# A change to a kernel

A Trainium2 kernel in raw Bass. Each change is traced through the code before it is run; then its result is given, and at the end why.

## The inputs

From the reference program:

~~~python
D_MODEL = 1024
BATCH = 1
SEQ = 512
DEPTH = 2
CHUNK = 64
Q_BLOCK = 128
A_HEADS = 8
A_HEAD_DIM = 64
A_WIDTH = A_HEADS * A_HEAD_DIM
IDX_HEADS = 8
IDX_DIM = 64
TOPK_MAX = 256
B_HEADS = 8
B_Q_LORA = 384
B_KV_LORA = 256
B_NOPE = 64
B_ROPE = 32
B_QK = B_NOPE + B_ROPE
B_V = 64
B_WIDTH = B_HEADS * B_V
ROPE_BASE = 10000.0
REL_BUCKETS = 32
REL_MAX_DIST = 128
D_FF = 2816
CONV_W = 3
EPS = 1e-6
IN_SIZES = (A_WIDTH, A_WIDTH, A_WIDTH,
            IDX_HEADS * IDX_DIM, IDX_DIM, IDX_HEADS,
            B_Q_LORA, B_KV_LORA, B_ROPE,
            D_MODEL, D_MODEL)
IN_COLS = 3 * A_WIDTH + IDX_HEADS * IDX_DIM + IDX_DIM + IDX_HEADS + B_Q_LORA + B_KV_LORA + B_ROPE + 2 * D_MODEL
DEPTH_2 = 1
HEAD_DIM = 64
DIL_PATTERNS = ((128, 1), (512, 4), (2048, 16))
DIL_BLOCK = 128
B_KV_HEADS = 2
B_GROUP = B_HEADS // B_KV_HEADS
CMP_LEN = 32
CMP_STRIDE = 16
CMP_HIDDEN = 128
SEL_BLOCK = 64
SEL_TOPN = 16
SEL_Q_CHUNK = 64
CMP_OVERLAP = (1.0, 2.0, 2.0, 2.0, 1.0)
WIN_LEN = 512
def setup_inputs(seed=0):
    out = dict(first_inputs(seed))
    for name, value in second_inputs(seed + 1).items():
        if name != "x":
            out[name + "_2"] = value
    return out
def setup_inputs(seed=0):
    import zlib
    import numpy as np
    out = dict(_drawn_inputs(seed))
    spreads = {}
    factors = {'rel_bias': 4.186,
     'norm_mix': 2.941,
     'a_q_norm': 8.0,
     'a_k_norm': 8.0,
     'b_cq_norm': 8.0,
     'b_ckv_norm': 8.0,
     'b_q_norm': 8.0,
     'b_k_norm': 8.0,
     'b_gate': 8.0,
     'conv_b': 4.359,
     'norm1_g_2': 8.0,
     'rel_bias_2': 5.532,
     'cmp_k_b1_2': 23.528,
     'cmp_v_b1_2': 64.0,
     'norm2_g_2': 4.819,
     'norm_f_g_2': 7.439}
    for name, (base, spread) in spreads.items():
        noise = np.random.default_rng([zlib.crc32(name.encode()), seed]).standard_normal(out[name].shape)
        drawn = base * np.exp(spread * noise) if base else spread * noise
        out[name] = jnp.asarray(drawn.astype(out[name].dtype))
    for name, factor in factors.items():
        out[name] = (out[name] * factor).astype(out[name].dtype)
    return out
~~~

## The kernel

This version passes the check below. Parts that the changes do not touch are left out, as marked.

~~~python
from contextlib import ExitStack
import numpy as np
import concourse.bass as bass
from concourse import mybir
F32 = mybir.dt.float32
F32R = mybir.dt.float32r
ALU = mybir.AluOpType
ACT = mybir.ActivationFunctionType
P = 128
S = 512
D = 1024
DC = D // P
LAYERS = 2
HEADS = 8
HD = 64
TOPK = 128
QL, KVL = 384, 256
QLC, KVLC = QL // P, KVL // P
QK, ROPE = 96, 32
FF = 2816
FC = FF // P
QB = S // P
NCMP = S // 16 - 1
# ... lines 24 to 26 left out
XPARTS = 4
BIG = 1e30
TAKEN, CLOSED = -3e38, -2e38
WT = 8
RING = 4
SPLIT = 2
HALVES = ((0, 12), (12, 10))
ARENA = 62
WIN = 2 * P * 2 + P
# ... lines 36 to 55 left out
C_ID = 0
# ... lines 57 to 59 left out
C_BOTH = C_QUAD + 34
C_VALID = C_BOTH + 34
# ... lines 62 to 64 left out
C_SIN = C_COS + S
C_CMP = C_SIN + S
C_N = C_CMP + QB * 32
# ... lines 68 to 76 stand in the diff
BESIDE_INDEX = [("cq", 0), ("cq", 1), ("cq", 2), ("ckv", 0), ("ckv", 1), ("qa", 0), ("qa", 1), ("qa", 2), ("qa", 3)]
INDEX_COUNT = (4, 4, 2, 2, 2, 2, 2, 3, 3)
# ... lines 79 to 93 left out
def plan_first():
# ... lines 95 to 104 left out
    for j in range(DC):
        projections, gates = [(("pb", j), "v"), (("pa", j), "v")], [(("gb", j), "a"), (("ga", j), "a")]
        t += gates + projections if j else projections + gates
    t += [(("out", j), "v") for j in range(DC)]
    for part, (first, n) in enumerate(HALVES):
        t += [(("up", j), "v") for j in range(2 * first, 2 * (first + n))]
        t += [(("down", part, j), "v") for j in range(DC)]
    return t
def plan_second():
# ... lines 114 to 120 stand in the diff
    for part, (first, n) in enumerate(HALVES):
        for j in range(first, first + n):
            t += [(("gate", j), "a"), (("upp", j), "v")]
        t += [(("down", part, j), "v") for j in range(DC)]
# ... lines 125 to 137 stand in the diff
MIX, FFN = 0, 1
class Norms:
# ... lines 140 to 166 left out
        self.tiles = len(tiles)
        self.count = count
        self.turns = len(items)
# ... lines 170 to 183 left out
    def wait_done(self, eng, L, key):
        eng.wait_ge(self.tile_done, L * self.tiles + self.index[key] + 1)
    def wait_taken(self, eng, L, key):
        who, c = self.release[self.index[key]]
        eng.wait_ge(self.taken[who], L * self.count[who] + c)
def cols(ap, first, n=1):
    return ap[:, first:first + n]
def two_blocks_kernel(nc, x_t, stream, w1, w2, par1, par2, consts, rows32, rows8, tables, spread, out_t, rows, scratch):
    with ExitStack() as ctx:
        def sb(name, shape, dt=F32):
            return ctx.enter_context(nc.sbuf_tensor(name, shape, dt))
        def sem(name):
            return ctx.enter_context(nc.semaphore(name))
# ... lines 197 to 200 left out
        cst = sb("cst", [P, C_N])
# ... lines 202 to 208 left out
        work = sb("work", [P, 6, S])
        small = sb("small", [P, 128])
# ... lines 211 to 216 left out
        turn = [ctx.enter_context(nc.psum_tensor(f"turned{i}", [P, S], F32)) for i in range(2)]
        stat = [ctx.enter_context(nc.psum_tensor(f"stat{i}", [P, S], F32)) for i in range(2)]
        def chunks(first, n):
            return arena[:, first:first + n, :]
        def parts(hi, lo, step=1):
            def at(k, cols=slice(0, S), rows=slice(0, P)):
# ... lines 223 to 226 left out
        h_mix = parts(24, 54)
        qn, qr, kn, kr = chunks(16, 4), chunks(20, 2), chunks(32, 4), chunks(22, 2)
        turned1 = chunks(54, 2 * SLOTS)
        strips = chunks(24, 8)
# ... lines 231 to 235 left out
        sel = chunks(50, 3)
# ... lines 237 to 244 left out
        aq, ak, av, bq = chunks(0, 4), chunks(4, 4), chunks(8, 4), chunks(12, 4)
        blocks_hi, blocks_lo = (arena_r[:, c:c + 4, :].rearrange("p c (k m) -> p (c k) m", m=P) for c in (32, 36))
# ... lines 247 to 253 stand in the diff
        strips_b = chunks(32, 8)
        y_2 = parts(lambda k: 12 + k if k < 4 else k, lambda k: 54 + k if k < 4 else k - 4)
# ... lines 256 to 260 left out
        ident = cols(cst, C_ID, P)
# ... lines 262 to 266 left out
        negmax, rsum, rinv = small[:, 32:40], small[:, 40:48], small[:, 48:56]
        top8 = small[:, 56:64]
        A = Section(sem, "one_", LAYERS, plan_first(), ITEMS_1)
        B = Section(sem, "two_", 1, plan_second(), ITEMS_2)
        norms = Norms(sem)
        landed = [sem(f"weights_landed{i}") for i in range(RING)]
# ... lines 273 to 284 left out
        strips_last_in = sem("strips_last_in")
# ... lines 286 to 300 left out
        hidden_done = sem("hidden_done")
        hidden_copied = sem("hidden_copied")
# ... lines 303 to 308 stand in the diff
        row_square = sem("row_square")
        row_used = sem("row_used")
# ... lines 311 to 331 left out
        gelu_done = sem("gelu_done")
        gates_ready = sem("gates_ready")
# ... lines 334 to 340 left out
        def prob(n, width):
            n %= PROBS
            return work[:, n, 0:width] if n < 6 else sq[:, n - 6, 0:width]
        def block_bank(n):
            return (turn + stat)[n]
        def latent_bank(name, k):
            return (stat[1] if k % 2 == 0 else turn[1 if name == "cq" else 0])[:, :]
        def plain(eng):
            eng.sem_inc(waited, 1)
# ... lines 350 to 381 left out
        def _(pe):
            state = {"block": 0, "begin": False}
            def matmul(out, lhs, rhs, start, stop, **kw):
                for n, (l, r) in enumerate(((lhs[1], rhs[0]), (lhs[0], rhs[1]), (lhs[0], rhs[0]))):
                    ins = pe.matmul(out, l, r, start=start and n == 0, stop=stop and n == 2, **kw)
                    if state["begin"]:
                        ins.then_inc(weights_begun, 1)
                        state["begin"] = False
                return ins
            def stage(sec, L, tiles, base):
                def weight(i=None, per=0, wide=1):
                    b = state["block"]
                    state["block"] += wide
                    n, at = b // WT, slice(b % WT * P, (b % WT + wide) * P)
                    if b % WT == 0:
                        value = L * tiles + (base + n + 1)
                        if i is not None:
                            value = value + i * per
                        pe.wait_ge(weights_split, value)
                        state["begin"] = True
                    return w_hi[:, n % SPLIT, at], w_lo[:, n % SPLIT, at]
# ... lines 403 to 408 left out
                def linear(key, rhs, nk, m=P, ready=None, signal=h_ready, after={}):
                    ps = bank(key)
                    for k in range(nk):
                        w = weight()
                        if ready is not None:
                            pe.wait_ge(signal, ready + (k + 1))
                        ins = matmul(ps[0:m, :], (w[0][:, 0:m], w[1][:, 0:m]), rhs(k), start=(k == 0), stop=(k == nk - 1))
                        if k == nk - 1:
                            ins.then_inc(sec.tile_done, 1)
                        if k in after:
                            after[k]()
# ... lines 420 to 474 left out
                def spread_rows(key, norm):
# ... lines 476 to 483 left out
                    for rows, start in ((rows_hi, True), (rows_lo, False)):
                        g = slice(64 * c, 64 * c + 64) if kind in ("qr", "kr") else slice(32 * c, 32 * c + 4)
                        at = dict(ka=P, kn=P, qr=2 * P, kr=3 * P).get(kind, 0)
                        ins = pe.matmul(out[:, :], spread_r[g, at:at + P], rows[g, :], start=start, stop=not start)
# ... lines 488 to 494 stand in the diff
                            beside[i]()
                        if i < sec.pairs:
                            pair = items[2 * i:2 * i + 2]
                            banks = [bank(("score",) + item) for item in pair]
                            score(banks, pair)
                        if LAG_TURN <= i < sec.pairs + LAG_TURN:
                            for n in (2 * (i - LAG_TURN), 2 * (i - LAG_TURN) + 1):
                                pe.wait_ge(sec.prob_odd if n % 2 else sec.prob_even, L * sec.pairs + n // 2 + 1)
                                if n >= 2:
                                    pe.wait_ge(sec.turn_taken, L * sec.turns + n - 1)
# ... lines 505 to 509 left out
                        if i >= LAG_PV:
                            m = i - LAG_PV
                            pair = items[2 * m:2 * m + 2]
                            _, _, b = pair[0]
                            if ready is not None:
                                ready(m)
# ... lines 516 to 528 stand in the diff
                def linear_tiles(key, rhs, nk, ready=None, signal=None):
                    linear_pair((key(0), key(1)), rhs, nk, ready=ready, signal=signal)
# ... lines 531 to 539 left out
            with pe.Fori(0, LAYERS) as L:
                state["block"] = 0
                weight, bank, lines, token_major, norm_sum, attention, linear_tiles, sums = stage(A, L, W1_TILES, 0)
                linear, linear_pair = lines
# ... lines 544 to 610 left out
                def last_keys():
                    head_sums("ka", 0, 0, False, True)
                    spread_b(3)()
# ... lines 614 to 624 left out
                    def products():
                        if b == 0:
                            spread_a(3)()
                            value_weights.extend(weight(wide=4) for _ in range(KVLC))
                        ps = bank(("vb", b))
                        for k in range(KVLC):
                            ins = matmul(ps[:, :], ckv(k, slice(b * P, (b + 1) * P)), value_weights[k], start=(k == 0),
                                         stop=(k == KVLC - 1))
                        ins.then_inc(A.tile_done, 1)
                        if b == LAG_TURN - 1:
                            spreads_over()
# ... lines 636 to 691 left out
                    n0 = A.tile_no(("up", 2 * first))
# ... lines 693 to 709 left out
                    linear_tiles(lambda j: ("down", part, j), parts(*hid), n, L * FC + first, hid_done)
# ... lines 711 to 716 left out
            linear, linear_pair = lines
            linear_pair((("aq", 0), ("aq", 1)), h_mix, DC, ready=LAYERS * 5 * DC,
                        beside={2: lambda: norm_sum(LAYERS, MIX)}, used=True)
# ... lines 720 to 725 left out
            def hidden_steps(first, last):
                for k in range(first, last):
                    pe.wait_ge(w1_ready, k // 2 + 1)
                    at = slice(k % 2 * 2 * P, k % 2 * 2 * P + 2 * P)
# ... lines 730 to 733 left out
            def hidden_over():
                pe.wait_ge(hidden_copied, 1)
                plain(pe)
                pe.transpose(turn[0][:, 0:P], work[:, 0, 0:P], ident).then_inc(hidden_turned, 1)
            def compressed():
                pe.wait_ge(w1_ready, 9)
                pe.wait_ge(gelu_done, 1)
# ... lines 741 to 747 stand in the diff
            hidden_steps(0, 6)
            linear(("bq", 1), h_mix, DC)
            hidden_steps(6, 16)
# ... lines 751 to 762 stand in the diff
                for e in range(2):
                    r = slice(e * HD, e * HD + HD)
                    if kind == "A":
                        if (h, b, e) == (0, 0, 0):
                            B.wait_taken(pe, 0, ("av", QB - 1))
# ... lines 768 to 777 stand in the diff
                                        start=True, stop=True)
                    ins.then_inc(B.tile_done, 1)
            def values2(item, k):
                kind, h, b = item
# ... lines 782 to 792 stand in the diff
                v0, a0, at = B.release[n0 + 1][1] - 1, B.release[n0][1] - 1, state["block"]
                pe.wait_ge(B.taken["v"], v0)
                if part == 0:
                    linear_pair((("gate", 0), ("upp", 0)), h_ffn, DC, ready=LAYERS * 5 * DC + 2 * DC,
                                beside={2: lambda: norm_sum(LAYERS, FFN)}, used=True)
# ... lines 798 to 811 left out
                linear_tiles(lambda j: ("down", part, j), parts(*hid), n, LAYERS * FC + first, hid_done)
            norm_sum(LAYERS + 1, MIX)
        @block.scalar
        def _(act):
# ... lines 816 to 820 left out
            def load_strips(dst, t, signal):
                act.wait_ge(rows_out, 16 * (t + 1))
                row = P * (WIN - 1)
                src = bass.AP(tensor=scratch.tensor, offset=t * HEADS * row + P - 1,
                              ap=[[WIN - 2, P], [row, HEADS], [1, S]])
                act.dma_start(dst[:, :, :], src).then_inc(signal, 16)
# ... lines 827 to 859 left out
            def norm_upper(base, dst, used=None, last=None):
                for k in range(DC):
# ... lines 862 to 867 left out
                    act.activation(dst(k)[0], turn[k % 2][:, :], ACT.Copy).then_inc(normed_hi, 1)
            def p1col(L, c):
                return p1[:, bass.ds(L * PC_N + c, 1)]
            def take(sec, L, key, dst, rows=P):
                act.activation(dst, psum[sec.tile_no(key) % 4][0:rows, :], ACT.Copy).then_inc(sec.taken["a"], 1)
            def attention(sec, L, turned, width, beside={}):
                items = sec.items
                for n in range(len(items) + 2 * LAG_TURN):
                    if n in beside:
                        beside[n]()
                    if n < len(items):
                        sec.wait_taken(act, L, ("score",) + items[n])
                        w = width(items[n])
                        act.activation(prob(n, w), prob(n, w), ACT.Exp, scale=-1.0,
                                       bias=negmax[:, n % 8:n % 8 + 1], accum_out=rsum[:, n % 8:n % 8 + 1])\
                           .then_inc(sec.exp_done, 1)
                    if n >= 2 * LAG_TURN:
                        m = n - 2 * LAG_TURN
                        kind, h, b = items[m]
# ... lines 887 to 894 stand in the diff
                if k % (DC // XPARTS) == 0:
                    act.wait_ge(load_x[k // (DC // XPARTS)], 16)
# ... lines 897 to 900 left out
            with act.Fori(0, LAYERS) as L:
# ... lines 902 to 909 left out
                norm_upper(L * 3 * DC, h_mix, L * 2 * (DC - 1), lambda: A.wait_done(act, L, ("qi", 1)))
# ... lines 911 to 915 left out
                act.activation(ki[HD:P, 0, :], both[HD:P, :], ACT.Copy).then_inc(A.taken["a"], 1)
# ... lines 917 to 978 left out
                    n0 = A.tile_no(("up", 2 * first))
# ... lines 980 to 1017 left out
            for n in range(8):
# ... lines 1019 to 1022 left out
                act.activation(turn[n % 2][:, :], w1_in[:, n, :], ACT.Copy).then_inc(w1_upper, 1)
# ... lines 1024 to 1027 left out
            act.activation(turn[0][:, 0:P + HD], w2_in, ACT.Copy).then_inc(w1_upper, 1)
            repeat_rows(act, 1)
            repeat_rows(act, 2)
            B.wait_taken(act, 0, ("v2", QB - 1))
            act.activation(arena[:, 46, 0:QB * 24], arena[:, 46, 0:QB * 24], ACT.Sigmoid).then_inc(gates_ready, 1)
# ... lines 1033 to 1036 left out
            load_strips(strips_b, 2, strips_branch_in)
            act.wait_ge(gelu_arg, 1)
# ... lines 1039 to 1049 stand in the diff
                square(LAYERS, FFN, k)
            root(LAYERS, FFN)
# ... lines 1052 to 1055 left out
            for part, (first, n) in enumerate(HALVES):
                n0 = B.tile_no(("gate", first))
                with act.Fori(0, n // 2) as i:
                    for s in (0, 2):
                        act.wait_ge(B.tile_done, i * 4 + (n0 + s + 1))
                        act.activation(work[:, s, :], psum[(n0 + s) % 4][:, :], ACT.Silu).then_inc(B.taken["a"], 1)
                    act.wait_ge(hid_done, i * 2 + (LAYERS * FC + first + 2))
            for k in range(DC):
                B.wait_taken(act, 0, ("down", 1, k))
# ... lines 1065 to 1067 left out
        def _(dve):
# ... lines 1069 to 1073 left out
            def split(src, dst):
                dve.tensor_copy(dst[0], src)
                dve.drain()
                return dve.tensor_tensor(dst[1], src, dst[0].bitcast(F32), ALU.subtract)
# ... lines 1078 to 1139 left out
            def norm_input(base, gain, scale, dst, pair=None, keep=newton[:, :], pair_at=3):
                for k in range(DC + 1):
                    if k < DC:
                        if k >= 2:
                            dve.drain()
                        dve.scalar_tensor_tensor(out=turn[k % 2][:, :], in0=x[:, k, :], scalar=gain(k), in1=scale,
                                                 op0=ALU.mult, op1=ALU.mult).then_inc(normed, 1)
                    if k >= 1:
                        hi, lo = dst(k - 1)
                        dve.wait_ge(normed_hi, base + k)
                        dve.tensor_tensor(lo, turn[(k - 1) % 2][:, :], hi.bitcast(F32), ALU.subtract).then_inc(h_ready, 1)
                    if k == pair_at and pair is not None:
                        dve.tensor_copy(keep, scale)
                        dve.drain()
                        pair(keep)
            def attention(sec, L, bias, width, gate, target, beside):
                items, group = sec.items, 0
                for i in range(sec.pairs + LAG_PV):
                    beside(i)
                    if i < sec.pairs:
                        for n in (2 * i, 2 * i + 1):
                            ps = tile(sec, L, ("score",) + items[n])
                            if n >= PROBS:
                                dve.wait_ge(sec.turn_done, L * len(items) + n - PROBS + 1)
                            w, c, masks = width(items[n]), n % 8, bias(items[n])
                            plain(dve)
                            took(dve.tensor_tensor_reduce(prob(n, w), ps[:, 0:w], masks, 1.0, 3e38,
                                                          ALU.add, ALU.min, negmax[:, c:c + 1]), sec)
# ... lines 1168 to 1181 stand in the diff
                        part, column = prob(n, width(items[n])), rinv[:, n % 8:n % 8 + 1]
                        scale = gate(items[n])
                        dve.tensor_scalar(part, part, column, scale, ALU.mult,
                                          ALU.bypass if scale is None else ALU.mult).then_inc(sec.prob_odd, 1)
                    if i >= LAG_PV and closes(items[2 * (i - LAG_PV)]):
                        m = i - LAG_PV
                        kind, h, _ = items[2 * m]
                        dve.wait_ge(sec.pv_done, L * sec.pairs + m + 1)
                        split(stat[group % 2][:, :], target(kind, h // 2)).then_inc(sec.pv_taken, 1)
                        group += 1
# ... lines 1192 to 1346 left out
                    n0 = A.tile_no(("up", 2 * first))
# ... lines 1348 to 1374 left out
                    ps = tile(B, 0, ("aq", c))[:, :]
# ... lines 1376 to 1405 left out
            def scaled_queries(name, dst, first, last):
                for c in range(first, last):
                    took(dve.tensor_scalar(dst[:, c, :], tile(B, 0, (name, c))[:, :], -HD ** -0.5, None, ALU.mult), B)
# ... lines 1409 to 1415 left out
            for n in range(9):
# ... lines 1417 to 1419 left out
                dve.tensor_tensor(lower_part, raw, upper_part.bitcast(F32), ALU.subtract).then_inc(w1_ready, 1)
            for b in range(QB):
                ps = tile(B, 0, ("v2", b))
# ... lines 1423 to 1431 left out
            dve.drain()
            dve.tensor_tensor(t, u, u, ALU.mult)
            dve.drain()
            dve.tensor_scalar(t, t, 0.044715, 1.0, ALU.mult, ALU.add)
            dve.drain()
            dve.tensor_tensor(t, t, u, ALU.mult).then_inc(gelu_arg, 1)
            dve.wait_ge(gelu_tanh, 1)
            dve.tensor_scalar(th, th, 1.0, 0.5, ALU.add, ALU.mult)
# ... lines 1440 to 1456 stand in the diff
                if kind == "A":
                    return None
                at = 3 * h + ("cmp", "sel", "win").index(kind)
                return gates[:, b, at:at + 1]
            def strips_landed(i):
                if i == 0:
# ... lines 1463 to 1470 stand in the diff
            norm_input(LAYERS * 3 * DC + DC, lambda k: cols(p2, P2_N2 + k), scale, h_ffn,
                       lambda kept: scale_pair(B, 0, (("gate", 0), ("upp", 0)), kept))
            for part, (first, n) in enumerate(HALVES):
                n0 = B.tile_no(("gate", first))
                a0 = B.release[n0][1] - 1
                with dve.Fori(0, n // 2) as i:
                    for s in (1, 3):
# ... lines 1478 to 1481 left out
                        dve.drain()
                        split(t, [arena_r[:, bass.ds(i * 2 + (h + s // 2), 1), :] for h in hid]).then_inc(hid_done, 1)
                residual(B, 0, lambda j: ("down", part, j), (LAYERS + 1, MIX) if part == 1 else None)
            dve.drain()
            last = inverse_root(LAYERS + 1, MIX)
# ... lines 1487 to 1491 left out
        def _(pool):
            whole, values = (WT, P), (WT // 4, V2)
# ... lines 1494 to 1497 left out
            def split_upper(number, s, arrived, begun=None, used=whole):
                pool.wait_ge(landed[s], arrived)
                pool.wait_ge(weights_begun, (number if begun is None else begun) + 1)
                plain(pool)
                n, width = used
                pool.tensor_tensor(blocks_of(w_hi[:, s % SPLIT, :], used), blocks_of(ring[:, s, :], used),
                                   cols(cst, C_ONE).unsqueeze(1).to_broadcast([P, n, width]), ALU.mult)\
                    .then_inc(weights_hi, 1)
            def split_lower(number, s, used=whole):
                pool.wait_ge(weights_hi, number + 1)
                pool.tensor_tensor(blocks_of(w_lo[:, s % SPLIT, :], used), blocks_of(ring[:, s, :], used),
                                   blocks_of(w_hi[:, s % SPLIT, :].bitcast(F32), used), ALU.subtract)\
                    .then_inc(weights_split, 1)
# ... lines 1511 to 1513 left out
            def group(number, turn):
                for s in range(RING):
                    split_tile(number + s, s, turn * 16 + 16)
            def normalise(sec, L, n, gate):
# ... lines 1518 to 1524 stand in the diff
            pads = W1_BLOCKS["pad"] // WT
            early, go_on = before // RING * RING, before + pads
            assert go_on % RING == RING - SPLIT
            pool.wait_ge(load_first, 16)
            with pool.Fori(0, LAYERS) as L:
# ... lines 1530 to 1540 left out
                pool.memset(maskb[0:64, S - 64:S], BIG).then_inc(maskb_ready, 1)
                pool.wait_ge(weights_split, L * W1_TILES + before)
                for n in range(before, go_on):
                    pool.wait_ge(landed[n % RING], place(n)[2])
                    pool.sem_inc(weights_hi, 1)
                    pool.sem_inc(weights_split, 1)
                for n in range(0, A.turns, 2):
# ... lines 1548 to 1551 left out
                    if n == A.turns // 4 + 2:
                        pool.wait_ge(strips_in, L * 16 + 16)
                        plain(pool)
                        pool.memset(strips[0:64, :, S - 64:S], BIG).then_inc(strips_ready, 1)
                    normalise(A, L, n, None)
# ... lines 1557 to 1563 stand in the diff
                    used[first + n] = values if k == "v2" else whole
                at += blocks
            for n in range(first, ready):
# ... lines 1567 to 1583 stand in the diff
def _bucket_one(rel):
    nb, exact = 16, 8
# ... lines 1586 to 1594 left out
def _constants():
# ... lines 1596 to 1610 left out
            c[r:r + 16, C_COS:C_COS + S] = np.cos(ang)
            c[r:r + 16, C_SIN:C_SIN + S] = np.sin(ang)
# ... lines 1613 to 1618 stand in the diff
    dist = S - 1 - np.arange(WIN)
    onehot = np.zeros((32, 2 * WIN), np.float32)
# ... lines 1621 to 1637 left out
def _blocks(w, order="col", width=P):
    k = w.shape[0] // P
    n = -(-w.shape[1] // width)
    out = np.zeros((n, k, P, P), w.dtype)
    for j in range(n):
        part = w[:, j * width:(j + 1) * width]
        out[j, :, :, :part.shape[1]] = part.reshape(k, P, part.shape[1])
    if order == "row":
        out = out.transpose(1, 0, 2, 3)
    return out.reshape(n * k, P, P)
def _paired(blocks, k):
    first = blocks[:2 * k].reshape(2, k, P, P).transpose(1, 0, 2, 3).reshape(-1, P, P)
# ... lines 1650 to 1654 left out
        gates = np.concatenate([gb_j, ga_j])
# ... lines 1656 to 1659 left out
    for at, n in HALVES:
        c = slice(at * P, (at + n) * P)
        pair = [_blocks(w[:, c]).reshape(n, DC, 1, P, P) for w in (first, second)]
# ... lines 1663 to 1667 left out
    first = np.stack([a[k][0].reshape(16, P, P) for k in ("cmp_k_w1_2", "cmp_v_w1_2")], axis=1)
# ... lines 1669 to 1672 left out
def _stream(a):
    parts = []
    for l in range(LAYERS):
# ... lines 1676 to 1683 left out
        turned, straight = _blocks(uq[:, :, HD:].reshape(QL, -1)), _blocks(uq[:, :, :HD].reshape(QL, -1))
# ... lines 1685 to 1690 left out
        up = a["w_up"][l]
# ... lines 1692 to 1694 left out
    aq, ak, av, bq, kc, vc, ksl, vsl, kw, vw, gl = np.split(z, np.cumsum(sizes)[:-1], axis=1)
    parts += [_paired(_blocks(aq[:, :2 * P]), DC), _paired(_blocks(np.concatenate([kc, vc], axis=1)), DC)]
# ... lines 1697 to 1703 stand in the diff
    b = np.concatenate(parts)
    assert b.shape[0] == WT * (LAYERS * W1_TILES + W2_TILES)
    return np.ascontiguousarray(b.reshape(-1, WT, P, P).transpose(0, 2, 1, 3)).reshape(-1, P, WT * P)
def _parameters(a):
    p = np.zeros((P, LAYERS, PC_N), np.float32)
    for l in range(LAYERS):
# ... lines 1710 to 1715 left out
        for gain, plain, turned in ((a["b_q_norm"][l], PC_BQ, PC_BQR), (a["b_k_norm"][l], PC_BK, PC_BKR)):
            q[:, plain], q[:, turned] = np.tile(gain[:HD], 2), np.tile(gain[HD:], 4)
# ... lines 1718 to 1752 left out
    rows = nc.dram_tensor("bias_kept", (3 * HEADS, WIN), F32, kind="Internal").ap()
# ... lines 1754 to 1757 left out
~~~

## The check

Each version is built for the chip and then run in the instruction-level simulator with its race detector on. The run must end, and the outputs must be finite and agree with the reference within bounds. A version can fail by a data race, a semaphore race, a deadlock, NaN or inf, wrong values, a read of memory that it has not written, or a refusal by the build. The simulator fills memory that was never written with NaN and refuses most reads of bytes that still belong to an earlier tile.

## Change 1, to the kernel above

~~~diff
--- before.py
+++ after.py
@@ -68,9 +68,9 @@
 W1_BLOCKS = dict(qi=32, misc=8, cq=24, ckv=16, qa=32, uqr=6, uqn=12, kn=8, fill=6, ka=32, va=32, vb=8, pad=24, merge=192,
                  out=64, up=352, down=176)
 W1_TILES = sum(W1_BLOCKS.values()) // WT
-W2_BLOCKS = dict(aq0=16, kc=8, vc=8, ksl=8, kw=8, bq0=8, v2=32, bq=24, aq=16, ak=32, av=32, out=64, up=352, down=176,
+W2_BLOCKS = dict(aq0=16, kc=8, vc=8, ksl=8, kw=8, bq0=8, v2=32, bq=24, aq=16, ak=24, av=32, ak3=8, out=64, up=352, down=176,
                  pad=16)
-BEFORE_ATTENTION_2 = ("aq0", "kc", "vc", "ksl", "kw", "bq0", "v2", "bq", "aq", "ak", "av")
+BEFORE_ATTENTION_2 = ("aq0", "kc", "vc", "ksl", "kw", "bq0", "v2", "bq", "aq", "ak", "av", "ak3")
 W2_TILES = sum(W2_BLOCKS.values()) // WT
 assert W1_TILES % RING == 0 and W2_TILES % RING == 0
 INDEX = [(b, h) for b in range(1, QB) for h in range(HEADS)]
@@ -114,7 +114,7 @@
     t = [(("aq", c), "v") for c in range(2)]
     t += [((name,), "v") for name in ("kc", "vc", "ksl", "kw")] + [(("bq", 0), "v")]
     t += [(("v2", b), "v") for b in range(QB)] + [(("bq", c), "v") for c in range(1, 4)]
-    t += [(("aq", c), "v") for c in range(2, 4)] + [(("ak", c), "v") for c in range(4)]
+    t += [(("aq", c), "v") for c in range(2, 4)] + [(("ak", c), "v") for c in range(3)]
     t += [(("av", b), "v") for b in range(QB)]
     t += attention_tiles(ITEMS_2)
     t += [(("out", j), "v") for j in range(DC)]
@@ -125,13 +125,13 @@
     return t
 LAG_TURN, LAG_PV, SLOTS, PROBS = 3, 4, 4, 8
 ITEMS_1 = [(k, 2 * c + e, b) for k in "ba" for c in range(HEADS // 2) for b in range(QB) for e in range(2)]
-ITEMS_2 = [(k, 2 * c + e, b) for c in range(HEADS // 2) for k in ("cmp", "sel", "win") for b in range(QB)
+ITEMS_2 = [(k, 2 * c + e, b) for c in range(HEADS // 2) for k in ("sel", "win") for b in range(QB)
            for e in range(2)]
 ITEMS_2 += [("A", 2 * c + e, b) for c in range(HEADS // 2) for b in range(QB) for e in range(2)]
 def opens(item):
-    return item[2] == 0 and item[0] not in ("sel", "win")
+    return item[2] == 0 and item[0] != "win"
 def closes(item):
-    return item[2] == QB - 1 and item[0] not in ("cmp", "sel")
+    return item[2] == QB - 1 and item[0] != "sel"
 def attention_tiles(items):
     return [(("score",) + item, "v") for item in items]
 NORMS = 2 * LAYERS + 3
@@ -247,7 +247,7 @@
         gelu = parts(40, 41)
         w1_in, w1_hi, w1_lo = arena[:, 16:24, :], arena_r[:, 4:12, :], arena_r[:, 16:24, :]
         w2_in, w2_hi, w2_lo = arena[:, 42, 0:P + HD], arena_r[:, 43, 0:P + HD], arena_r[:, 42, 0:P + HD]
-        k_cmp, v_cmp = chunks(44, 1), chunks(45, 1)
+        k_cmp, v_cmp, cmp_turned = chunks(44, 1), chunks(45, 1), chunks(40, 2)
         gates = arena[:, 46, 0:QB * 24].rearrange("p (b n) -> p b n", n=24)
         ksl, kw, v2 = chunks(47, 2), chunks(49, 2), chunks(51, 2)
         turned2 = chunks(16, 2 * SLOTS)
@@ -303,6 +303,14 @@
         hidden_turned = sem("hidden_turned")
         compressed_done = sem("compressed_done")
         compressed_copied = sem("compressed_copied")
+        cmp_score = sem("cmp_score")
+        cmp_masked = sem("cmp_masked")
+        cmp_exp = sem("cmp_exp")
+        cmp_prob = sem("cmp_prob")
+        cmp_turn = sem("cmp_turn")
+        cmp_taken = sem("cmp_taken")
+        keys_done = sem("keys_done")
+        keys_taken = sem("keys_taken")
         selected = sem("selected")
         rope_raw = sem("rope_raw")
         rope_ready = sem("rope_ready")
@@ -488,7 +496,7 @@
                     ins.then_inc(spread_done, 1)
                 def row_sums():
                     return latent_sums, head_sums, rope_sums, spread_rows
-                def attention(score, values, turned, keys, beside={}, ready=None):
+                def attention(score, values, turned, keys, beside={}, ready=None, opening=None):
                     items, group = sec.items, 0
                     for i in range(sec.pairs + LAG_PV):
                         if i in beside:
@@ -516,13 +524,14 @@
                             pe.wait_ge(sec.turn_taken, L * sec.turns + 2 * m + 2)
                             if opens(pair[0]) and group >= 2:
                                 pe.wait_ge(sec.pv_taken, L * sec.groups + group - 1)
+                            opened = opens(pair[0]) and opening is not None and opening(stat[group % 2], pair)
                             nk, width = keys(pair[0])
                             for k in range(nk):
                                 for e in range(2):
                                     ins = pe.matmul(stat[group % 2][e * HD:(e + 1) * HD, b * P:(b + 1) * P],
                                                     values(pair[e], k),
                                                     turned[0:width, 2 * (m % SLOTS) + e, k * P:(k + 1) * P],
-                                                    start=(opens(pair[0]) and k == 0),
+                                                    start=(opens(pair[0]) and not opened and k == 0),
                                                     stop=(closes(pair[0]) and k == nk - 1), skip_group_check=True)
                             ins.then_inc(sec.pv_done, 1)
                             group += closes(pair[0])
@@ -741,7 +750,7 @@
                 matmul(turn[1][:, 0:64], (w2_hi[:, 0:P], w2_lo[:, 0:P]), gelu(0, slice(0, 64)), start=True, stop=True,
                        skip_group_check=True)
                 for g in range(2):
-                    ins = matmul(turn[1][0:32, 64 + g * HD:64 + (g + 1) * HD], gelu(0, slice(64 + g * 32, 96 + g * 32)),
+                    ins = matmul(turn[1][:, 64 + g * HD:64 + (g + 1) * HD], gelu(0, slice(64 + g * P, 64 + g * P + P)),
                                  (w2_hi[:, P:P + HD], w2_lo[:, P:P + HD]), start=True, stop=True, skip_group_check=True)
                 ins.then_inc(compressed_done, 1)
             pe.wait_ge(blocks_ready, 4)
@@ -751,12 +760,59 @@
             linear(("bq", 2), h_mix, DC, after={3: hidden_over})
             linear(("bq", 3), h_mix, DC)
             linear(("aq", 2), h_mix, DC, after={1: compressed})
-            linear(("aq", 3), h_mix, DC)
-            for c in range(4):
-                linear(("ak", c), h_mix, DC)
+            def compare(b):
+                def scores():
+                    if b == 0:
+                        B.wait_taken(pe, 0, ("bq", 3))
+                        pe.wait_ge(compressed_copied, 1)
+                        plain(pe)
+                    if b >= 2:
+                        pe.wait_ge(cmp_masked, b - 1)
+                        plain(pe)
+                    for h in range(HEADS):
+                        r, at = slice(h % 2 * HD, h % 2 * HD + HD), slice(h // 2 * 32, h // 2 * 32 + 32)
+                        ins = pe.matmul(block_bank(2 * (b % 2) + h % 2)[:, at], bq[r, h // 2, b * P:(b + 1) * P],
+                                        k_cmp[r, 0, h // 4 * 32:h // 4 * 32 + 32], start=True, stop=True,
+                                        skip_group_check=True)
+                        if h >= HEADS - 2:
+                            ins.then_inc(cmp_score, 1)
+                return scores
+            def turn_compared(b):
+                def turns():
+                    pe.wait_ge(cmp_masked, QB)
+                    pe.wait_ge(cmp_prob, b + 1)
+                    plain(pe)
+                    for g in range(2):
+                        ins = pe.transpose(block_bank(b)[:, g * P:(g + 1) * P], work[:, b, g * P:(g + 1) * P], ident)
+                    ins.then_inc(cmp_turn, 1)
+                return turns
+            linear(("aq", 3), h_mix, DC, after={2 * b + 1: compare(b) for b in range(QB)})
+            linear(("ak", 0), h_mix, DC)
+            for c in range(1, 3):
+                linear(("ak", c), h_mix, DC, after={3: turn_compared(2 * c - 2), 7: turn_compared(2 * c - 1)})
             token_major("av", h_mix, DC)
-            B.wait_taken(pe, 0, ("bq", 3))
-            pe.wait_ge(compressed_copied, 1)
+            pe.wait_ge(cmp_taken, QB)
+            plain(pe)
+            def last_keys(part):
+                def products():
+                    for k in (2 * part, 2 * part + 1):
+                        ins = matmul(stat[1][:, :], weight(), h_mix(k), start=(k == 0), stop=(k == DC - 1),
+                                     skip_group_check=True)
+                    if part == 3:
+                        ins.then_inc(keys_done, 1)
+                return products
+            def compressed_values(bank, pair):
+                kind, h, _ = pair[0]
+                if kind != "sel":
+                    return False
+                if h == 2:
+                    pe.wait_ge(keys_taken, 1)
+                    plain(pe)
+                for e in range(2):
+                    r, g = slice((h + e) % 4 * 32, (h + e) % 4 * 32 + 32), h // 4
+                    pe.matmul(bank[e * HD:(e + 1) * HD, :], v_cmp[r, 0, g * HD:(g + 1) * HD], cmp_turned[r, g, :],
+                              start=True, stop=False, skip_group_check=True)
+                return True
             def score2(banks, pair):
                 kind, h, b = pair[0]
                 keys, queries = slice(0, (b + 1) * P), slice(b * P, (b + 1) * P)
@@ -768,10 +824,6 @@
                             plain(pe)
                         ins = pe.matmul(banks[e][:, keys], aq[r, h // 2, queries], ak[r, h // 2, keys],
                                         start=True, stop=True)
-                    elif kind == "cmp":
-                        g = h // 4
-                        ins = pe.matmul(banks[e][:, 0:NCMP], bq[r, h // 2, queries],
-                                        k_cmp[r, 0, g * 32:g * 32 + NCMP], start=True, stop=True)
                     else:
                         k = ksl if kind == "sel" else kw
                         ins = pe.matmul(banks[e][:, keys], bq[r, h // 2, queries], k[r, h // 4, keys],
@@ -782,11 +834,10 @@
                 if kind == "A":
                     return av[:, k, h * HD:(h + 1) * HD]
                 g = h // 4
-                if kind == "cmp":
-                    return v_cmp[0:NCMP, 0, g * HD:(g + 1) * HD]
                 c = k % 2 * 256 + (kind == "win") * P + g * HD
                 return v2[:, k // 2, c:c + HD]
-            attention(score2, values2, turned2, lambda item: (1, NCMP) if item[0] == "cmp" else (item[2] + 1, P))
+            attention(score2, values2, turned2, lambda item: (item[2] + 1, P),
+                      {part + 1: last_keys(part) for part in range(4)}, opening=compressed_values)
             linear_tiles(lambda j: ("out", j), y_2, DC, 0, B.pv_taken)
             for part, (first, n) in enumerate(HALVES):
                 n0 = B.tile_no(("gate", first))
@@ -887,8 +938,8 @@
                         if m >= 2 * SLOTS:
                             act.wait_ge(sec.pv_done, L * sec.pairs + m // 2 - SLOTS + 1)
                         act.wait_ge(sec.turn_done, L * len(items) + m + 1)
-                        rows, w = (NCMP, P) if kind == "cmp" else (P, (b + 1) * P)
-                        act.activation(turned[0:rows, m % (2 * SLOTS), 0:w], turn[m % 2][0:rows, 0:w], ACT.Copy)\
+                        w = (b + 1) * P
+                        act.activation(turned[:, m % (2 * SLOTS), 0:w], turn[m % 2][:, 0:w], ACT.Copy)\
                            .then_inc(sec.turn_taken, 1)
             act.wait_ge(load_p1, 16)
             for k in range(DC):
@@ -1039,11 +1090,20 @@
             act.activation(work[:, 3, 0:P], work[:, 2, 0:P], ACT.Tanh, scale=GELU_C).then_inc(gelu_tanh, 1)
             act.wait_ge(compressed_done, 1)
             act.activation(k_cmp[:, 0, 0:64], turn[1][:, 0:64], ACT.Copy)
-            act.activation(v_cmp[0:NCMP, 0, 0:P], turn[1][0:NCMP, 64:64 + P], ACT.Copy).then_inc(compressed_copied, 1)
+            act.activation(v_cmp[:, 0, 0:P], turn[1][:, 64:64 + P], ACT.Copy).then_inc(compressed_copied, 1)
             load_table(ACT.Exp)
-            B.wait_done(act, 0, ("av", QB - 1))
-            load_strips(strips, 1, strips_last_in)
-            attention(B, 0, turned2, lambda item: NCMP if item[0] == "cmp" else (item[2] + 1) * P)
+            for b in range(QB):
+                act.wait_ge(cmp_masked, b + 1)
+                act.activation(work[:, b, 0:2 * P], work[:, b, 0:2 * P], ACT.Exp, scale=-1.0).then_inc(cmp_exp, 1)
+            for b in range(QB):
+                act.wait_ge(cmp_turn, b + 1)
+                act.activation(cmp_turned[:, :, b * P:(b + 1) * P],
+                               block_bank(b)[:, 0:2 * P].rearrange("p (g q) -> p g q", q=P), ACT.Copy).then_inc(cmp_taken, 1)
+            def take_keys():
+                act.wait_ge(keys_done, 1)
+                act.activation(ak[:, 3, :], stat[1][:, :], ACT.Copy).then_inc(keys_taken, 1)
+                load_strips(strips, 1, strips_last_in)
+            attention(B, 0, turned2, lambda item: (item[2] + 1) * P, {10: take_keys})
             for k in range(DC):
                 B.wait_taken(act, 0, ("out", k))
                 raw_upper(LAYERS * 5 * DC + 2 * DC, k, lambda k: cols(p2, P2_N2 + k), h_ffn)
@@ -1168,14 +1228,10 @@
                     if 1 <= i <= sec.pairs:
                         c, (kind, _, b) = 2 * (i - 1) % 8, items[2 * (i - 1)]
                         dve.wait_ge(sec.exp_done, L * len(items) + 2 * i)
-                        if kind in ("cmp", "sel", "win"):
+                        if kind in ("sel", "win"):
                             dve.tensor_scalar(rsum[:, c:c + 2], rsum[:, c:c + 2], 1e-30, None, ALU.max)
                             dve.drain()
                         ins = dve.reciprocal(rinv[:, c:c + 2], rsum[:, c:c + 2])
-                        if kind == "cmp" and b == 0:
-                            dve.drain()
-                            ins = dve.tensor_tensor(rinv[:, c:c + 2], rinv[:, c:c + 2],
-                                                    cols(cst, C_VALID).to_broadcast([P, 2]), ALU.mult)
                         ins.then_inc(sec.inverse_ready, 1)
                         dve.drain()
                         n = 2 * i - 1
@@ -1440,17 +1496,57 @@
             dve.drain()
             dve.tensor_tensor(t, th, u, ALU.mult)
             dve.drain()
-            split(t, gelu(0, slice(0, P))).then_inc(gelu_done, 1)
+            split(t[:, 0:HD], gelu(0, slice(0, HD)))
+            repeated = [part.rearrange("p (g r n) -> p g r n", r=4, n=32) for part in gelu(0, slice(HD, HD + 2 * P))]
+            split(t[:, HD:P].rearrange("p (g n) -> p g n", n=32).unsqueeze(2).to_broadcast([P, 2, 4, 32]), repeated)\
+                .then_inc(gelu_done, 1)
             scaled_queries("bq", bq, 2, 4)
-            scaled_queries("aq", aq, 2, 4)
-            for c in range(4):
+            scaled_queries("aq", aq, 2, 3)
+            def by_head(ap):
+                return ap.unsqueeze(2).to_broadcast([P, HEADS, 32])
+            def mask_compared(b):
+                part, least = work[:, b, 0:2 * P].rearrange("p (h n) -> p h n", n=32), small[:, 64 + 8 * b:72 + 8 * b]
+                hidden_keys = cst[:, C_CMP + b * 32:C_CMP + b * 32 + 32].unsqueeze(1).to_broadcast([P, 4, 32])
+                dve.wait_ge(cmp_score, 2 * b + 2)
+                for e in range(2):
+                    dve.tensor_tensor(work[:, b, 0:2 * P].rearrange("p (c e n) -> p c e n", e=2, n=32)[:, :, e, :],
+                                      block_bank(2 * (b % 2) + e)[:, 0:P].rearrange("p (c n) -> p c n", n=32),
+                                      hidden_keys, ALU.add)
+                dve.drain()
+                dve.tensor_reduce(least, part, mybir.AxisListType.X, ALU.min)
+                dve.drain()
+                dve.tensor_tensor(part, part, by_head(least), ALU.subtract).then_inc(cmp_masked, 1)
+            def norm_compared(b):
+                part, share = work[:, b, 0:2 * P].rearrange("p (h n) -> p h n", n=32), small[:, 8 * b:8 * b + 8]
+                dve.wait_ge(cmp_exp, b + 1)
+                dve.tensor_reduce(share, part, mybir.AxisListType.X, ALU.add)
+                dve.drain()
+                dve.tensor_scalar(share, share, 1e-30, None, ALU.max)
+                dve.drain()
+                dve.reciprocal(share, share)
+                dve.drain()
+                if b == 0:
+                    dve.tensor_tensor(share, share, cols(cst, C_VALID).to_broadcast([P, HEADS]), ALU.mult)
+                    dve.drain()
+                dve.tensor_tensor(share, share, gates[:, b, 0:24:3], ALU.mult)
+                dve.drain()
+                dve.tensor_tensor(part, part, by_head(share), ALU.mult).then_inc(cmp_prob, 1)
+            dve.wait_ge(gates_ready, 1)
+            mask_compared(0)
+            mask_compared(1)
+            norm_compared(0)
+            scaled_queries("aq", aq, 3, 4)
+            mask_compared(2)
+            norm_compared(1)
+            mask_compared(3)
+            norm_compared(2)
+            norm_compared(3)
+            for c in range(3):
                 took(dve.tensor_copy(ak[:, c, :], tile(B, 0, ("ak", c))[:, :]), B)
             for b in range(QB):
                 took(dve.tensor_copy(av[:, b, :], tile(B, 0, ("av", b))[:, :]), B)
             def bias2(item):
                 kind, h, b = item
-                if kind == "cmp":
-                    return cst[:, C_CMP + b * 32:C_CMP + b * 32 + NCMP]
                 return (strips if kind == "A" else strips_b)[:, h, (QB - 1 - b) * P:S]
             def gate2(item):
                 kind, h, b = item
@@ -1463,8 +1559,9 @@
                     dve.wait_ge(strips_branch_in, 16)
                 if B.items[2 * min(i, B.pairs - 1)][0] == "A":
                     dve.wait_ge(strips_last_in, 16)
-            dve.wait_ge(gates_ready, 1)
-            attention(B, 0, bias2, lambda item: NCMP if item[0] == "cmp" else (item[2] + 1) * P, gate2,
+            dve.wait_ge(cmp_turn, QB)
+            plain(dve)
+            attention(B, 0, bias2, lambda item: (item[2] + 1) * P, gate2,
                       lambda kind, c: y_2(c + (4 if kind == "A" else 0)), strips_landed)
             residual(B, 0, lambda j: ("out", j), (LAYERS, FFN), (LAYERS * 2 * DC + DC, h_ffn))
             scale = inverse_root(LAYERS, FFN)
@@ -1518,7 +1615,7 @@
                 kind, h, b = sec.items[n]
                 pool.wait_ge(sec.inverse_ready, L * sec.pairs + n // 2 + 1)
                 plain(pool)
-                part = prob(n, NCMP if kind == "cmp" else (b + 1) * P)
+                part = prob(n, (b + 1) * P)
                 pool.tensor_scalar(part, part, rinv[:, n % 8:n % 8 + 1], 1.0 if gate is None else gate, ALU.mult,
                                    ALU.mult).then_inc(sec.prob_even, 1)
             before = -(-sum(W1_BLOCKS[k] for k in ("qi", "misc", "cq", "ckv", "qa", "ka", "va", "uqr", "uqn", "kn", "fill", "vb")) // WT)
@@ -1557,7 +1654,7 @@
                 with pool.Fori((go_on + SPLIT) // RING, W1_TILES // RING) as i:
                     group(L * W1_TILES + i * RING, L * (W1_TILES // RING) + i)
             first, last = LAYERS * W1_TILES, LAYERS * W1_TILES + W2_TILES - W2_BLOCKS["pad"] // WT
-            ready = first + sum(W2_BLOCKS[k] for k in BEFORE_ATTENTION_2) // WT + 1
+            ready = first + sum(W2_BLOCKS[k] for k in BEFORE_ATTENTION_2) // WT
             at, used = 0, {}
             for k, blocks in W2_BLOCKS.items():
                 for n in range(at // WT, -(-(at + blocks) // WT)):
@@ -1567,17 +1664,25 @@
                 split_tile(n, n % RING, 16 * (n // RING + 1), used[n])
             for n in range(0, B.turns, 2):
                 kind, h, b = B.items[n]
+                if n in (10, 26):
+                    m = ready + n // 26
+                    pool.wait_ge(keys_done, 1)
+                    split_upper(m, m % RING, 16 * (m // RING + 1), ready)
+                if n in (18, 42):
+                    m = ready + n // 42
+                    split_lower(m, m % RING)
                 if kind == "A":
                     normalise(B, 0, n, None)
                     continue
-                if (kind, h, b) == ("cmp", 0, 0):
+                if n == 0:
                     pool.wait_ge(gates_ready, 1)
                     plain(pool)
                 at = 3 * h + ("cmp", "sel", "win").index(kind)
                 normalise(B, 0, n, gates[:, b, at:at + 1])
-            for n in range(ready, -(-ready // RING) * RING):
+            go_on = ready + SPLIT
+            for n in range(go_on, -(-go_on // RING) * RING):
                 split_tile(n, n % RING, 16 * (n // RING + 1))
-            with pool.Fori(-(-ready // RING), last // RING) as i:
+            with pool.Fori(-(-go_on // RING), last // RING) as i:
                 group(i * RING, i)
             for n in range(last // RING * RING, last):
                 split_tile(n, n % RING, 16 * (n // RING + 1))
@@ -1613,6 +1718,7 @@
     t, n = np.arange(S), np.arange(NCMP)
     hidden = (n[None, :] * 16 + 31) > t[:, None]
     for b in range(QB):
+        c[:, C_CMP + 32 * b + NCMP] = BIG
         c[:, C_CMP + 32 * b:C_CMP + 32 * b + NCMP] = np.where(hidden[b * P:(b + 1) * P], BIG, 0)
     c[:, C_VALID] = np.arange(P) >= 31
     c[:, C_EPS] = EPS
@@ -1697,7 +1803,7 @@
     q, keys = _blocks(bq), _blocks(ak)
     parts += [_blocks(ksl), _blocks(kw), q[:DC]]
     parts += [_blocks(np.concatenate([vsl, vw, gl, np.zeros((D, P), z.dtype)], axis=1), "row")]
-    parts += [q[DC:], _blocks(aq[:, 2 * P:]), keys, _blocks(av, "row")]
+    parts += [q[DC:], _blocks(aq[:, 2 * P:]), keys[:3 * DC], _blocks(av, "row"), keys[3 * DC:]]
     parts += [_paired(_blocks(np.roll(a["w_out_2"][0], -D // 2, axis=0)), DC)]
     parts += _ffn(a["w_gate_2"][0], a["w_up_2"][0], a["w_down_2"][0])
     parts += [np.zeros((W2_BLOCKS["pad"], P, P), z.dtype)]
~~~

### Trace

1. The diff in order.
 - W2_BLOCKS and plan: `ak` becomes 24 blocks, a new `ak3` of 8 follows `av`; tile ("ak",3) goes.
 - ITEMS_2, `opens`, `closes`: "cmp" items go, and "sel" opens a group.
 - `cmp_turned = chunks(40, 2)`; eight new semaphores.
 - PE `attention`: an `opening` hook alters `start`.
 - `compressed`: v_cmp is written on 128 rows.
 - PE: `compare`, `turn_compared`, `last_keys`, `compressed_values`, in turn/stat banks and work[0..3].
 - ACT: exp, `cmp_turned` copies, `take_keys`, later strip load.
 - DVE: repeated gelu, `mask_compared`, `norm_compared`, wait on `cmp_turn`.
 - Pool: tiles `ready` and `ready+1` are split during attention.
 - Constants: column NCMP is BIG. Stream: keys are reordered.

2. Stream and tile counts. Blocks before attention are 56+32+24+16+24+32+8 = 192, so 24 tiles. W1 sums to 1024, 128 tiles, so first = 256 and ready = 280. W2 stays at 800 blocks, 100 tiles, so last = 354. The stream places `keys[:3 * DC]`, then av, then `keys[3 * DC:]`, matching PE's use: ak 0 to 2, av, then `last_keys`. Its eight `weight()` calls consume tile 279, and "out" starts at 280. This agrees.

3. Does Pool split the later tiles safely and in count? The first loop does 256 to 279. At n=10, m=280; at n=18, its lower part; at n=26, m=281; at n=42, its lower part. `split_upper` is given begun=ready, so it waits for 281, the same value tile 280 normally needs. Tile 281 overwrites the SPLIT slot of tile 279, and `pool.wait_ge(keys_done, 1)` stands on the last matmul using 279. `weights_hi` reaches 281 and then 282 in order. go_on = 282, the range does 282 and 283, and the Fori covers 71 to 87, ending at 351; 352 and 353 follow. None is skipped or doubled.

4. Can Pool or ACT stall on `keys_done`? PE emits the parts at i=1..4, at the head of each trip. By i=4 it has needed only the turns of pair 0 (i=3), so Pool n=0 suffices. Pool waits at n=10. ACT waits at n=10; its n=9 needs turn_done 4, produced by PE at i=4 after the keys. PE's group 1 opens at m=8, i=12, and waits for `keys_taken`, which ACT gives at n=10. No cycle.

5. The compares. Bank indices are 0 and 1 for b=0, 2 and 3 for b=1, then 0 and 1 again after `cmp_masked` 1, and 2 and 3 after 2. Each block increments `cmp_score` twice, in PE order, and DVE waits 2b+2. Before b=0, PE waits for ("bq",3) and `compressed_copied`, so ACT's read of turn[1] is over and the hidden transpose in turn[0] was consumed upstream of it. Even heads use rows 0-63 into one bank, odd heads 64-127 into the other, so row tiles do not share a bank. The earlier users of stat banks stand partly in omitted lines; the printed hidden and gelu chain precedes `compressed_copied`.

6. Does the DVE order deadlock? DVE does aq 2, waits for gates, masks 0 and 1, norm 0, then takes aq 3. Compare 3 needs `cmp_masked` 2, already given by then. The aq 3 tile increments `tile_done` before `after[7]`. Masks 2 and 3 and the remaining norms need ACT's exps only. PE's `turn_compared(0)` in ak 1 waits for masked 4; DVE reaches it without an ak tile. The gates come from ACT before gelu. The order of takes, aq then ak 0 to 2 then av, equals the plan.

7. work[0..3]: DVE writes after `cmp_score`; ACT exps after `cmp_masked`; DVE scales after `cmp_exp`; PE transposes after `cmp_prob`; DVE attention rewrites after `cmp_turn` 4. Each dependent DVE pair has a `drain`, which answers the Trainium skill's VectorE page: its per-op pipeline flush does not make a same-engine read-after-write safe. small[0:32] and small[64:96] miss negmax, rsum, rinv and top8.

8. Banks afterwards. Turn b goes to block_bank(b) after all four masks; ACT copies after `cmp_turn`; PE waits for `cmp_taken` 4 before attention. `last_keys` uses stat[1], while group 0 uses stat[0] from i=4. Group 1 waits for ACT's read.

9. Accumulation. `compressed_values` writes 64 partitions by 512 columns with start=True, then the sel and win matmuls have start False: the opening sel pair because `opened` is True, the others because `opens` is False. By the Trainium skill's PSUM page, a first_mm clears bits over the bank and the quadrants written; e=0 and e=1 take separate quadrants. Thus the sums add. "A" returns False and keeps its start at b=0. Does the mid-kernel reuse meet old readers? `pv_taken` is waited before `opening` runs.

10. Indices. Transposing work[:, b, g*128:...] puts head 4g+j, key n on row 32j+n. v_cmp has the 32 keys repeated four times, because the gelu columns 64..319 hold (g, r, n), and `64 + g * P` picks g. Rows (h+e)%4*32 are at 0/32/64/96, legal row starts by the Trainium skill's TensorE page. `cmp_turned` reuses gelu chunks 40 and 41 after `compressed_done`; strips_b ends at 39.

11. Pad key 31. Column 31 gets BIG, so a live row gives exp 0. Rows under 31 of block 0 have all entries 1e30, exps 1, and C_VALID makes the share 0. Row 31 of v_cmp must be finite; the previous code already put all 32 columns per group through gelu and matmul.

12. h_mix lifetime. Its hi chunks 24..31 receive strips only after `keys_done`. Its lo chunks 54..57 receive y_2 from i=11 on, after `pv_done` 8, later in PE order than the keys.

13. Operands. The gelu broadcast has three free dims, within the four-pair layout; mask inputs are one PSUM and one SBUF. New semaphores number eight, no SBUF grows.

14. The forecast is a pass. The riskiest new access is `last_keys` in stat[1] with the slot reuse of tile 281; `keys_done` and `keys_taken` close it. Remaining doubt lies in the omitted bank users and the shifted tile parity, since 23 tiles now precede the scores, though printed banks are taken modulo 4.

Verdict before the run: it passes the check (chance of passing: 80 in 100).

### Result

The version passed the check. It also gave the right result on a Trainium2 chip.

## Why change 1 passed

A near version failed with a data race:

~~~text
PsumBankConflict: PSUM bank conflict (core 0): PE WRITE(turned0) and the earlier PE WRITE(turned0) both use PSUM bank 4, partitions 0-31, and nothing orders them: the earlier instruction is PE instruction #7505 and engine PE is only synchronized with PE instructions through #7480. PSUM collision: two Tensor Engine matmuls from different row tiles (stationary operands at SBUF partitions 0 and 64, tiling mode 64x128) write the same PSUM bank quadrant (partitions 0-127 and 0-127) without ordering. The PE array runs different row tiles of one tiling mode concurrently; on trn2 this is NRT error 1004 (PSUM_COLLISION) at 4 or more fp32 columns per matmul and silently wrong sums at 1-2 columns.
[cut]
~~~

From that version to this one:

~~~diff
--- before.py
+++ after.py
@@ -767,13 +767,18 @@
                         pe.wait_ge(compressed_copied, 1)
                         plain(pe)
+                    if b >= 2:
+                        pe.wait_ge(cmp_masked, b - 1)
+                        plain(pe)
                     for h in range(HEADS):
-                        r = slice(h % 2 * HD, h % 2 * HD + HD)
-                        ins = pe.matmul(block_bank(b)[:, h * 32:h * 32 + 32], bq[r, h // 2, b * P:(b + 1) * P],
+                        r, at = slice(h % 2 * HD, h % 2 * HD + HD), slice(h // 2 * 32, h // 2 * 32 + 32)
+                        ins = pe.matmul(block_bank(2 * (b % 2) + h % 2)[:, at], bq[r, h // 2, b * P:(b + 1) * P],
                                         k_cmp[r, 0, h // 4 * 32:h // 4 * 32 + 32], start=True, stop=True,
                                         skip_group_check=True)
-                    ins.then_inc(cmp_score, 1)
+                        if h >= HEADS - 2:
+                            ins.then_inc(cmp_score, 1)
                 return scores
             def turn_compared(b):
                 def turns():
+                    pe.wait_ge(cmp_masked, QB)
                     pe.wait_ge(cmp_prob, b + 1)
                     plain(pe)
@@ -1502,7 +1507,10 @@
             def mask_compared(b):
                 part, least = work[:, b, 0:2 * P].rearrange("p (h n) -> p h n", n=32), small[:, 64 + 8 * b:72 + 8 * b]
-                hidden_keys = cst[:, C_CMP + b * 32:C_CMP + b * 32 + 32].unsqueeze(1).to_broadcast([P, HEADS, 32])
-                dve.wait_ge(cmp_score, b + 1)
-                dve.tensor_tensor(part, block_bank(b)[:, 0:2 * P].rearrange("p (h n) -> p h n", n=32), hidden_keys, ALU.add)
+                hidden_keys = cst[:, C_CMP + b * 32:C_CMP + b * 32 + 32].unsqueeze(1).to_broadcast([P, 4, 32])
+                dve.wait_ge(cmp_score, 2 * b + 2)
+                for e in range(2):
+                    dve.tensor_tensor(work[:, b, 0:2 * P].rearrange("p (c e n) -> p c e n", e=2, n=32)[:, :, e, :],
+                                      block_bank(2 * (b % 2) + e)[:, 0:P].rearrange("p (c n) -> p c n", n=32),
+                                      hidden_keys, ALU.add)
                 dve.drain()
                 dve.tensor_reduce(least, part, mybir.AxisListType.X, ALU.min)
~~~

The easiest place to break was the compressed scores. Even heads read `bq` and `k_cmp` at partitions 0-63 and odd heads at 64-127, so they are different row tiles, and each fills all 128 output partitions. Here `block_bank(2 * (b % 2) + h % 2)[:, at]` sends the two parities to different banks.

The near version wrote all eight heads to `block_bank(b)`. Its message reports two PE writes to `turned0`, stationary operands at partitions 0 and 64, unordered. The pair is likely an even and an odd head of `compare(0)`. The deciding rule is in the message and in the PSUM skill page: row tiles of one tiling mode must not write one bank quadrant together.

Each block now takes two banks, so reuse needs new waits. `pe.wait_ge(cmp_masked, b - 1)` holds blocks 2 and 3 until the mask has read blocks 0 and 1. `pe.wait_ge(cmp_masked, QB)` holds the transposes until all four masks are done. `if h >= HEADS - 2` gives one increment per parity, and DVE waits for `2 * b + 2`. No chip run of the near version is shown; at 32 columns the message predicts error 1004.

The trace in hindsight. The forecast was right. Step 5 decided it: it found that the parities lie in separate banks ("so row tiles do not share a bank") and that bank reuse waits on `cmp_masked`; step 8 adds the transposes after all four masks. One sentence of step 6 is false: masks 2 and 3 do not need ACT's exps, they wait for PE's `cmp_score` at 6 and 8. Its finding stands, because `compare(3)` needs only `cmp_masked` 2, which DVE gives before it takes aq 3. Recounted: 192 blocks before attention, `ready` 280, `go_on` 282, 23 tiles before the scores, group 1 at i=12. Step 5 left the earlier users of the stat banks partly to omitted lines, and step 14 left open the bank users and the shifted tile parity; the passing run settles both in the simulator, and the right result on a Trainium2 chip agrees. Step 14 named `last_keys` as the riskiest access, whereas the near version broke in the compares.

To carry over. When a change issues matmuls whose stationary operands start at different partitions, check that different row tiles of one tiling mode do not write the same PSUM bank quadrant without ordering. Where the split over banks makes later blocks reuse a bank, check the wait for its last reader.
